# A change to a kernel

A Trainium2 kernel in Tile. Each change is traced through the code before it is run; then its result is given, and at the end why.

## The inputs

From the reference program:

~~~python
D_MODEL = 1024
BATCH = 1
SEQ = 1024
DEPTH = 2
CHUNK = 64
D_MIX = D_MODEL
D_RET = D_MIX // 2
D_SB = D_MIX - D_RET
RET_HEADS = 4
RET_HEAD_DIM = D_RET // RET_HEADS
SB_HEADS = 8
SB_HEAD_DIM = D_SB // SB_HEADS
Q_BLOCK = 128
ROPE_BASE = 10000.0
EPS = 1e-6
ADA_SCALE = 0.2
SPLIT_SIZES = [D_RET] * 4 + [D_SB] * 4
D_IN = sum(SPLIT_SIZES)
kernel_name = "hybrid_retention_stickbreaking_block"
_drawn_inputs = setup_inputs
def setup_inputs(seed: int = 0) -> dict:
    key = jax.random.key(seed)
    ks = jax.random.split(key, 8)
    f32 = jnp.float32
    x = jax.random.normal(ks[0], (BATCH, SEQ, D_MODEL), f32)
    c = jax.random.normal(ks[1], (BATCH, D_MODEL), f32)
    norm_g = 1.0 + 0.02 * jax.random.normal(ks[2], (DEPTH, D_MODEL), f32)
    w_ada = jax.random.normal(ks[3], (DEPTH, D_MODEL, 3 * D_MODEL), f32) * (ADA_SCALE * D_MODEL ** -0.5)
    b_ada = 0.02 * jax.random.normal(ks[4], (DEPTH, 3 * D_MODEL), f32)
    w_in = jax.random.normal(ks[5], (DEPTH, D_MODEL, D_IN), f32) * (D_MODEL ** -0.5)
    w_out = jax.random.normal(ks[6], (DEPTH, D_MIX, D_MODEL), f32) * (D_MIX ** -0.5)
    final_g = 1.0 + 0.02 * jax.random.normal(ks[7], (D_MODEL,), f32)
    return {"x": x, "c": c, "norm_g": norm_g, "w_ada": w_ada, "b_ada": b_ada,
            "w_in": w_in, "w_out": w_out, "final_g": final_g}
def setup_inputs(seed=0):
    import zlib
    import numpy as np
    out = dict(_drawn_inputs(seed))
    spreads = {}
    factors = {'norm_g': 8.0, 'b_ada': 3.616, 'final_g': 2.861}
    for name, (base, spread) in spreads.items():
        noise = np.random.default_rng([zlib.crc32(name.encode()), seed]).standard_normal(out[name].shape)
        drawn = base * np.exp(spread * noise) if base else spread * noise
        out[name] = __import__('jax').numpy.asarray(drawn.astype(out[name].dtype))
    for name, factor in factors.items():
        out[name] = (out[name] * factor).astype(out[name].dtype)
    return out
~~~

## The kernel

This version passes the check below.

~~~python
import math
from contextlib import ExitStack
import numpy as np
import concourse.bass as bass
import concourse.tile as tile
from concourse import mybir
from concourse._compat import with_exitstack
from concourse.masks import make_identity
F16 = mybir.dt.float16
BF16 = mybir.dt.bfloat16
F32 = mybir.dt.float32
AF = mybir.ActivationFunctionType
ALU = mybir.AluOpType
PSUM = bass.MemoryType.PSUM
DRAM = bass.MemoryType.DRAM
P = 128
S = 1024
D = 1024
DEPTH = 2
NK = D // P
NT = S // P
CH = 512
EPS = 1e-6
WS = 256.0
HS = 1.0
DS = 1.0 / (WS * HS)
AS = 256.0
def retention_constants():
    f = np.float32
    lg = np.log1p(-(f(2.0) ** (f(-5.0) - np.arange(4, dtype=f)))).astype(f)
    i = np.arange(P, dtype=f)
    m, c = i[:, None], i[None, :]
    same = (i[:, None] // 64) == (i[None, :] // 64)
    later = (c // 64) > (m // 64)
    scale = f(P ** -0.5)
    mask = np.zeros((P, 4, P), f)
    qdec = np.exp((i[:, None] + f(1.0)) * lg[None, :]).astype(np.float64)
    for h in range(4):
        dec = np.exp((np.abs(c - m) - (c + 1)).astype(np.float64) * lg[h])
        mask[:, h] = np.where(same | later, dec * np.exp((m - 127.0) * lg[h]), 0.0)
    kdec = (np.exp((f(127.0) - i)[:, None] * lg[None, :]) * scale).astype(f)
    bdec = [float(np.exp(f(P) * lg[h])) for h in range(4)]
    cols = np.concatenate([kdec * f(DS), EPS / qdec ** 2], 1).astype(f)
    return mask, cols, bdec
def rotary_constants():
    f = np.float32
    inv = (f(10000.0) ** (-np.arange(64, dtype=f) / f(64))).astype(f)
    ang = (np.arange(S, dtype=f)[:, None] * inv[None, :]).astype(f)
    cs = np.stack([np.cos(ang.astype(np.float64)), np.sin(ang.astype(np.float64))]) * DS
    return np.ascontiguousarray(
        cs.astype(f).reshape(2, NT, P, 64).transpose(2, 1, 0, 3)
    )
def diagonal_mask():
    i = np.arange(P)
    return np.where(i[None, :] < i[:, None], 0.0, -1e30).astype(np.float32)
MASK, COLS, BDEC = retention_constants()
class Engine:
    def __init__(self, flow, kind, real):
        self.flow, self.kind, self.real = flow, kind, real
    def __getattr__(self, name):
        real = getattr(self.real, name)
        def run(*args, **kw):
            ins_ = real(*args, **kw)
            outs = [kw.get("out", args[0] if args else None)]
            ins = [a for a in (*args[0 if "out" in kw else 1:], *(v for k, v in kw.items() if k != "out"))
                   if isinstance(a, bass.AP)]
            outs += [kw["accum_out"]] if "accum_out" in kw else []
            self.flow.note(self.kind, name, outs, ins)
            self.flow.log.append((ins_, self.kind, self.flow.st_, self.flow.clock[self.kind], outs[0].tensor.name))
        return run
class Flow:
    def __init__(self):
        self.clock = dict(pe=0.0, act=0.0, dve=0.0, pool=0.0, dma=0.0)
        self.streams = []
        self.done = {}
        self.ready = {}
        self.used = {}
        self.rings = {}
        self.big = set()
        self.bank = {}
        self.log = []
        self.end = 0.0
        self.n = 0
    def ring(self, tile, tag, bufs):
        r = self.rings.setdefault(tag, [])
        if len(r) >= bufs:
            self.used[tile.tensor.name] = self.used.get(r[-bufs], 0.0)
        r.append(tile.tensor.name)
        return tile
    def price(self, kind, name, outs, ins):
        n = outs[0].free_size()
        if kind == "pe":
            passes = 4 if ins[0].dtype == F32 else 1
            if name == "transpose":
                return 109 if passes == 4 else 64
            return max(n / 2.4, 30) * passes * (0.6 if outs[0].shape[0] == 64 else 1) + 2
        if kind == "act":
            scales = sum(1 for a in ins[1:] if a.free_size() == 1)
            return n / 1.2 + (51 if ins[0].space == PSUM else 93) + 93 * scales
        if kind == "dve":
            n = max([n] + [a.free_size() for a in ins])
            return (n + 65) / 0.96
        if kind == "pool":
            return (464 if name == "tensor_tensor" else 156) if n == 1 else 93 + 2.53 * n
        return outs[0].free_nbytes() * 128 / 360 + 50
    def part(self, a):
        name = a.tensor.name
        return (name, a.offset) if name in self.big else name
    def note(self, kind, name, outs, ins):
        t = self.clock[kind]
        for a in ins:
            t = max(t, self.ready.get(self.part(a), 0.0))
        for a in outs:
            t = max(t, self.used.get(a.tensor.name, 0.0))
        for a in (*ins, *outs):
            if a.space == PSUM:
                t = max([t] + [e + 60 for k, e in self.bank.get(a.tensor.name, {}).items() if k != kind])
        if kind == "dma":
            t = max(t, self.clock["pe"])
        e = t + self.price(kind, name, outs, ins)
        self.clock[kind] = e
        self.st_ = t
        for a in (*ins, *outs):
            if a.space == PSUM:
                self.bank.setdefault(a.tensor.name, {})[kind] = e
            if a.tensor.name not in self.big:
                self.used[a.tensor.name] = max(self.used.get(a.tensor.name, 0.0), e)
        e += 1900 if kind == "dma" else 60
        for a in outs:
            self.ready[self.part(a)] = max(self.ready.get(self.part(a), 0.0), e)
        self.end = e
    def mark(self, key):
        self.done[key] = self.end
    def spawn(self, rank, gen, needs=(), room=None, eng=None):
        self.n += 1
        self.streams.append([rank, self.n, gen, needs, room, eng, self.clock["pe"]])
    def at(self, s):
        rank, n, gen, needs, room, eng, t = s
        if room is not None and not room():
            return None
        for k in needs:
            if isinstance(k, bass.AP):
                t = max(t, self.ready[self.part(k)])
            elif k in self.done:
                t = max(t, self.done[k])
            else:
                return None
        if eng is not None:
            t = max(t, self.clock[eng] - 300)
        return t
    def run(self):
        while self.streams:
            can = [(t, s) for t, s in ((self.at(s), s) for s in self.streams) if t is not None]
            if not can:
                raise RuntimeError("no stream can go on: " + "; ".join(
                    f"{s[2].__name__} {[k for k in s[3] if isinstance(k, tuple)]}" for s in self.streams))
            ready = [s for t, s in can if t <= self.clock["pe"]]
            if ready:
                s = min(ready, key=lambda s: s[:2])
            else:
                t, s = min(can, key=lambda c: (c[0], c[1][0], c[1][1]))
                for m_ in self.streams:
                    if m_[0] == MAIN:
                        why = str([k[:2] if isinstance(k, tuple) else k.tensor.name for k in m_[3] if (self.done.get(k, 1e12) if isinstance(k, tuple) else self.ready[self.part(k)]) > self.clock["pe"]]) + (" room" if m_[4] is not None and not m_[4]() else "") + getattr(m_[2].gi_yieldfrom, "__name__", "")
                        self.why = getattr(self, "why", {}); self.why[why] = self.why.get(why, 0) + t - self.clock["pe"]
                self.clock["pe"] = t
            try:
                r = next(s[2])
            except StopIteration:
                self.streams.remove(s)
                continue
            r = r if isinstance(r, tuple) else (r,)
            s[3:6] = (*r, *((), None, None)[len(r):])
class Room:
    def __init__(self, n):
        self.n = n
    def has(self, n=1):
        return lambda: self.n >= n
DRAIN, FEED, RETAIN, NORM, ATTEND, ADAPT, MAIN = range(7)
@with_exitstack
def trunk(ctx: ExitStack, tc, x, c, norm_g, w_ada, b_ada, w_in, w_out, final_g,
          rot, rmask, rcols, dmask, out):
    nc = tc.nc
    flow = Flow()
    pe, act, dve, pool, sp = (Engine(flow, k, e) for k, e in (
        ("pe", nc.tensor), ("act", nc.scalar), ("dve", nc.vector), ("pool", nc.gpsimd), ("dma", nc.sync)))
    const = ctx.enter_context(tc.tile_pool(name="const", bufs=1))
    big = ctx.enter_context(tc.tile_pool(name="big", bufs=1))
    wk = ctx.enter_context(tc.tile_pool(name="wk", bufs=2))
    ps = ctx.enter_context(tc.tile_pool(name="ps", bufs=2, space=PSUM))
    dram = ctx.enter_context(tc.tile_pool(name="dram", bufs=1, space=DRAM))
    ctx.enter_context(tc.manual_schedule())
    N4 = 6
    room4, roomq, roomv, rooms = Room(N4), Room(2), Room(2), Room(2)
    roomr, roomw, rooma = Room(2), Room(2), Room(1)
    roomat, roomst, roomt, roomrot = Room(4), Room(3), Room(4), Room(2)
    def f4(name):
        return flow.ring(wk.tile([P, 1024], F32, tag="f4", bufs=N4, name=name), "f4", N4)
    def f2(name, tag="f2", bufs=4):
        return flow.ring(wk.tile([P, 512], F32, tag=tag, bufs=bufs, name=name), tag, bufs)
    def bank(name, tag="g", bufs=5):
        return flow.ring(ps.tile([P, 512], F32, tag=tag, bufs=bufs, name=name), tag, bufs)
    def apart(tile):
        flow.big.add(tile.tensor.name)
        return tile
    ident = const.tile([P, P], F32, name="ident")
    make_identity(nc, ident)
    identb = const.tile([P, P], BF16, name="identb")
    dve.tensor_copy(identb, ident)
    ones = const.tile([P, P], F32, name="ones")
    pool.memset(ones, 1.0)
    nhalf = const.tile([P, 1], F32, name="nhalf")
    pool.memset(nhalf, -0.5)
    x_v = x.rearrange("o (b p) d -> (o b) p d", p=P)
    out_v = out.rearrange("o (b p) d -> (o b) p d", p=P)
    x1 = dram.tile([NT, P, D], F32, name="x1")
    x2 = dram.tile([NT, P, D], F32, name="x2")
    c_sb = const.tile([P, NK], F32, name="c_sb")
    sp.dma_start(out=c_sb, in_=c.rearrange("o (p k) -> (o p) k", k=NK))
    rows = const.tile([64, P], F32, name="rows")
    sp.dma_start(out=rows[0:48], in_=b_ada.rearrange("l (r q) -> (l r) q", q=P))
    sp.dma_start(out=rows[48:64], in_=norm_g.rearrange("l (r q) -> (l r) q", q=P))
    c_act = const.tile([P, NK], F32, name="c_act")
    act.activation(c_act, c_sb, AF.Sigmoid)
    dve.tensor_mul(c_act, c_act, c_sb)
    bg = const.tile([P, 64], F32, name="bg")
    bgp = bank("bgp")
    pe.transpose(bgp[:, :64], rows, ident[:64, :64])
    dve.tensor_copy(bg, bgp[:, :64])
    rcols_sb = const.tile([P, 8], F32, name="rcols_sb")
    dmask_sb = const.tile([P, P], BF16, name="dmask_sb")
    def load_constants():
        d32 = f2("d32")
        sp.dma_start(out=d32[:, :P], in_=dmask)
        dve.tensor_copy(dmask_sb, d32[:, :P])
        sp.dma_start(out=rcols_sb, in_=rcols)
    shs = [const.tile([P, NK], F32, name=f"sh{l}") for l in range(DEPTH)]
    s1s = [const.tile([P, NK], F32, name=f"s1{l}") for l in range(DEPTH)]
    gates = {}
    def staged(srcs, use, ahead=2):
        sts = []
        for k in range(len(srcs)):
            while len(sts) < min(k + ahead + 1, len(srcs)):
                if len(sts) > k and not roomst.n:
                    break
                yield (), roomst.has()
                roomst.n -= 1
                st = f2("wst", "wst", 3)
                src = srcs[len(sts)]
                dst = st if len(src.shape) == 2 else st.rearrange("p (s q) -> p s q", s=4)
                sp.dma_start(out=dst, in_=src)
                sts.append(st)
            yield [sts[k]], None, "dve"
            yield from use(k, sts[k])
            roomst.n += 1
    def ada_half(l, third, hf):
        acc = f2("acc", "ada", 1)
        src = w_ada[l].rearrange("(p k) f -> p k f", k=NK)
        f0 = third * D + hf * 512
        def use(k, st):
            if k == 0:
                dve.tensor_scalar(acc, st, c_act[:, 0:1], None, op0=ALU.mult)
            else:
                dve.scalar_tensor_tensor(out=acc, in0=st, scalar=c_act[:, k:k + 1], in1=acc,
                                         op0=ALU.mult, op1=ALU.add)
            yield ()
        yield from staged([src[:, k, f0:f0 + 512] for k in range(NK)], use)
        yield [acc]
        return acc
    def modulation(l):
        for third, m in ((1, s1s[l]), (0, shs[l])):
            for hf in range(2):
                acc = yield from ada_half(l, third, hf)
                pt = bank("pm")
                for k in range(4):
                    pe.matmul(pt[:, k:k + 1], acc[:, k * P:(k + 1) * P], ones[:, 0:1],
                              start=True, stop=True)
                c0 = l * 24 + third * 8 + hf * 4
                dve.tensor_add(m[:, hf * 4:hf * 4 + 4], pt[:, :4], bg[:, c0:c0 + 4])
            if third == 1:
                dve.tensor_scalar(m, m, 1.0, HS, op0=ALU.add, op1=ALU.mult)
                dve.tensor_mul(m, m, bg[:, 48 + l * 8:48 + l * 8 + 8])
            else:
                dve.tensor_scalar(m, m, HS, None, op0=ALU.mult)
        flow.mark(("mod", l))
    def gate_rows(l):
        gate = wk.tile([P, D], F32, tag="gate", bufs=1, name="gate")
        sp.dma_start(out=gate, in_=b_ada[l:l + 1, 2 * D:3 * D].broadcast_to([P, D]))
        for hf in range(2):
            acc = yield from ada_half(l, 2, hf)
            pt = bank("pg")
            pe.matmul(pt, ones, acc, start=True, stop=True)
            gs = gate[:, hf * 512:(hf + 1) * 512]
            dve.tensor_add(gs, pt, gs)
        gates[l] = gate
        flow.mark(("gate", l))
    def adapt(l):
        yield from gate_rows(l)
        if l + 1 < DEPTH:
            yield from modulation(l + 1)
    def rstd_of(xt, junk):
        ss = wk.tile([P, 1], F32, tag="ss", bufs=4, name="ss")
        act.activation(junk, xt, AF.Square, accum_out=ss)
        ms = wk.tile([P, 1], F32, tag="ms", bufs=4, name="ms")
        pool.tensor_scalar(ms, ss, 1.0 / D, EPS, op0=ALU.mult, op1=ALU.add)
        r = wk.tile([P, 1], F32, tag="rs", bufs=4, name="rs")
        pool.tensor_tensor(out=r, in0=ms, in1=nhalf[:, 0:1], op=ALU.pow)
        return r
    def normalised(xt):
        xn = f4("xn")
        r = rstd_of(xt, xn)
        yield [r]
        act.mul(xn, xt, r[:, 0:1])
        return xn
    H = {}
    def h_chunk(l, ch, xns):
        if ch == 0:
            H[l] = (apart(big.tile([P, NK, S], F16, tag="hh", name="hh")),
                    apart(big.tile([P, NK, S], F16, tag="hl", name="hl")))
        hh, hl = H[l]
        for k in range(NK):
            yield xns, roomt.has(), "dve"
            roomt.n -= 1
            pt = bank("pht")
            for j in range(4):
                pe.transpose(pt[:, j * P:(j + 1) * P], xns[j][:, k * P:(k + 1) * P], ident)
            h32 = f2("h32")
            dve.tensor_scalar(h32, pt, s1s[l][:, k:k + 1], shs[l][:, k:k + 1],
                              op0=ALU.mult, op1=ALU.add)
            sl = slice(ch * CH, (ch + 1) * CH)
            flow.spawn(DRAIN, h_parts(l, ch, k, sl, h32), [h32])
        room4.n += 4
    def h_parts(l, ch, k, sl, h32):
        hh, hl = H[l]
        act.copy(hh[:, k, sl], h32)
        yield [hh[:, k, sl]]
        dve.tensor_sub(hl[:, k, sl], h32, hh[:, k, sl])
        flow.mark(("h", l, ch, k))
        roomt.n += 1
    W = {}
    def feed():
        for g, pieces in groups:
            yield (), roomw.has()
            roomw.n -= 1
            wh = apart(wk.tile([P, NK, 512], F16, tag="wh", bufs=2, name="wh"))
            wl = apart(wk.tile([P, NK, 512], F16, tag="wl", bufs=2, name="wl"))
            W[g] = (wh, wl)
            def use(k, st):
                act.mul(wh[:, k], st, WS)
                yield [wh[:, k]], None, "dve"
                dve.scalar_tensor_tensor(out=wl[:, k], in0=st, scalar=WS, in1=wh[:, k],
                                         op0=ALU.mult, op1=ALU.subtract)
                flow.mark(("w", g, k))
            yield from staged([pieces(k) for k in range(NK)], use)
    def in_pieces(l, first, off):
        src = w_in[l].rearrange("(k p) (s q) -> k p s q", p=P, s=8)
        return lambda k: src[k][:, first:first + 4, off:off + P]
    def out_pieces(l, hf):
        src = w_out[l].rearrange("(k p) f -> k p f", p=P)
        return lambda k: src[k][:, hf * 512:(hf + 1) * 512]
    groups = []
    for l in range(DEPTH):
        for i in range(4):
            groups.append((("P", l, i), in_pieces(l, 4, i * P)))
            groups.append((("R", l, i), in_pieces(l, 0, i * P)))
        for hf in range(2):
            groups.append((("O", l, hf), out_pieces(l, hf)))
    def three(acc, ah, al, bh, bl, keys):
        for k in range(NK):
            yield keys(k)
            pe.matmul(acc, ah(k), bh(k), start=(k == 0), stop=False)
            pe.matmul(acc, ah(k), bl(k), start=False, stop=False)
            pe.matmul(acc, al(k), bh(k), start=False, stop=(k == NK - 1))
    Y = {}
    Q = {}
    def stick_project(l, p):
        hh, hl = H[l]
        g = ("P", l, p)
        yield [("w", g, 0)], lambda: roomq.n >= 1 and roomv.n
        roomq.n -= 1
        roomv.n -= 1
        wh, wl = W[g]
        q2 = [apart(wk.tile([P, S], F16, tag="q2", bufs=4, name=f"q2{j}")) for j in range(2)]
        k2 = [apart(wk.tile([P, 2, S], F16, tag="k2", bufs=4, name=f"k2{j}")) for j in range(2)]
        vh = [apart(wk.tile([P, 4, P], F16, tag="vh", bufs=4, name=f"vh{j}")) for j in range(2)]
        vl = [apart(wk.tile([P, 4, P], F16, tag="vl", bufs=4, name=f"vl{j}")) for j in range(2)]
        sgs = [None, None]
        Q[l, p] = q2, k2, vh, vl, sgs
        def project(col, ch):
            acc = bank("acc", "pj", 2)
            cs = slice(col * P, (col + 1) * P)
            ts = slice(ch * CH, (ch + 1) * CH)
            yield from three(acc, lambda k: wh[:, k, cs], lambda k: wl[:, k, cs],
                             lambda k: hh[:, k, ts], lambda k: hl[:, k, ts],
                             lambda k: [("w", g, k), ("h", l, ch, k)])
            return acc
        def queries(col, ch, acc):
            ts = slice(ch * CH, (ch + 1) * CH)
            fl = wk.tile([P, 2, CH], F16, tag="fl", bufs=1, name="fl")
            act.mul(fl[:, 0], acc, DS)
            yield [fl]
            dve.scalar_tensor_tensor(out=fl[:, 1], in0=acc, scalar=DS, in1=fl[:, 0],
                                     op0=ALU.mult, op1=ALU.subtract)
            yield [fl]
            for j in range(2):
                rows_j = slice(64 * j, 64 * j + 64)
                for up in range(2):
                    rows_u = slice(64 * up, 64 * up + 64)
                    if col == 0:
                        sp.dma_start(out=q2[j][rows_u, ts], in_=fl[rows_j, up])
                    else:
                        sp.dma_start(out=k2[j][rows_u, :, ts], in_=fl[rows_j])
            flow.mark(("qk"[col], l, p, ch))
        def values(ch, acc):
            v32 = f2("v32", "v32", 2)
            act.mul(v32, acc, DS)
            yield [v32]
            pt = bank("pvt")
            for j in range(4):
                pe.transpose(pt[:, j * P:(j + 1) * P], v32[:, j * P:(j + 1) * P], ident)
            pv = pt.rearrange("p (j e) -> p j e", j=4)
            yield [pt]
            act.copy(vh[ch], pv)
            yield [vh[ch]]
            dve.tensor_sub(vl[ch], pv, vh[ch])
            flow.mark(("v", l, p, ch))
        def gates_of(ch, acc):
            yield (), roomt.has()
            roomt.n -= 1
            sig = f2("sig")
            act.activation(sig, acc, AF.Sigmoid, scale=DS)
            sg = wk.tile([P, CH], F32, tag="sgs", bufs=2, name="sg")
            yield [sig]
            dve.scalar_tensor_tensor(out=sg, in0=acc, scalar=DS, in1=sig, op0=ALU.mult, op1=ALU.mult)
            sgs[ch] = sg
            roomt.n += 1
            flow.mark(("sg", l, p, ch))
        for ch in range(2):
            for col in range(3):
                acc = yield from project(col, ch)
                flow.spawn(DRAIN, values(ch, acc) if col == 2 else queries(col, ch, acc), [acc])
            if ch == 0:
                flow.spawn(ATTEND, attend(l, p))
        for ch in range(2):
            acc = yield from project(3, ch)
            yield (), rooms.has()
            rooms.n -= 1
            flow.spawn(DRAIN, gates_of(ch, acc), [acc])
        roomw.n += 1
    def attend(l, p):
        yield (), rooma.has()
        rooma.n -= 1
        at = {}
        for b in range(NT):
            for j in range(2):
                ch = b // 4
                need = [(o, l, p, i) for i in range(ch + 1) for o in "qk"]
                yield need, room4.has(2)
                room4.n -= 2
                flow.spawn(ATTEND, head_block(l, p, b, j, at))
            if b == 0:
                flow.spawn(ATTEND, weigh(l, p, at))
    def head_block(l, p, b, j, at):
        q2, k2 = Q[l, p][:2]
        n = (b + 1) * P
        beta = f4("beta")
        keep = f4("keep")
        for s0 in range(0, n, 512):
            w = min(512, n - s0)
            z = bank("z")
            qb = q2[j][:, b * P:(b + 1) * P]
            pe.matmul(z[:, :w], qb, k2[j][:, 0, s0:s0 + w], start=True, stop=False)
            if s0 + w == n:
                pe.matmul(z[:, w - P:w], identb, dmask_sb, start=False, stop=False)
            pe.matmul(z[:, :w], qb, k2[j][:, 1, s0:s0 + w], start=False, stop=True)
            yield [z]
            act.activation(keep[:, s0:s0 + w], z[:, :w], AF.Sigmoid, scale=-0.125)
            act.activation(beta[:, s0:s0 + w], z[:, :w], AF.Sigmoid, scale=0.125)
            if s0 + w < n:
                yield (), None, "act"
        if b == NT - 1:
            roomq.n += 0.5
        yield [keep], None, "dve"
        kr = keep[:, :n][:, ::-1]
        dve.tensor_tensor_scan(out=kr, data0=kr, data1=kr, initial=1.0,
                               op0=ALU.mult, op1=ALU.bypass)
        yield [keep, beta], None, "dve"
        dve.scalar_tensor_tensor(out=beta[:, :n - 1], in0=beta[:, :n - 1], scalar=AS,
                                 in1=keep[:, 1:n], op0=ALU.mult, op1=ALU.mult)
        room4.n += 1
        keys = [("tr", l, p, *((b, 0) if j else (b - 1, 1)))] if b + j else []
        nt = (b + 4) // 4
        yield [beta, *keys], roomat.has(nt), "dve"
        roomat.n -= nt
        flow.mark(("tr", l, p, b, j))
        parts = []
        for g0 in range(0, b + 1, 4):
            m = min(4, b + 1 - g0)
            pt = bank("pat")
            for i in range(m):
                pe.transpose(pt[:, i * P:(i + 1) * P],
                             beta[:, (g0 + i) * P:(g0 + i + 1) * P], ident)
            ah = wk.tile([P, 512], F16, tag="ah", bufs=4, name="ah")
            al = wk.tile([P, 512], F16, tag="al", bufs=4, name="al")
            parts.append((ah, al))
            yield [pt]
            act.copy(ah[:, :m * P], pt[:, :m * P])
            yield [ah], None, "dve"
            dve.tensor_sub(al[:, :m * P], pt[:, :m * P], ah[:, :m * P])
        room4.n += 1
        at[b, j] = parts
        flow.mark(("at", l, p, b, j))
    def weigh(l, p, at):
        vh, vl, sgs = Q[l, p][2:]
        yh, yl = Y[l]
        for b in range(NT):
            yield [("at", l, p, b, 0), ("at", l, p, b, 1), ("v", l, p, b // 4)]
            if b % 4 == 0:
                av = bank("av", "av", 1)
            os = slice((b % 4) * P, (b % 4 + 1) * P)
            for sb in range(b + 1):
                i = slice((sb % 4) * P, (sb % 4 + 1) * P)
                for r in range(3):
                    for j in range(2):
                        ah, al = at[b, j][sb // 4]
                        v = (vh, vh, vl)[r]
                        a = (ah, al, ah)[r]
                        pe.matmul(av[64 * j:64 * j + 64, os], v[sb // 4][:, sb % 4, 64 * j:64 * j + 64],
                                  a[:, i], start=(sb == 0 and r == 0), stop=(sb == b and r == 2))
            roomat.n += 2 * ((b + 4) // 4)
            if b % 4 == 3:
                ch = b // 4
                if ch == 1:
                    roomv.n += 1
                yield [av, ("sg", l, p, ch)], roomt.has()
                roomt.n -= 1
                ts = slice(ch * CH, (ch + 1) * CH)
                y32 = f2("y32")
                dve.scalar_tensor_tensor(out=y32, in0=av, scalar=1.0 / AS, in1=sgs[ch],
                                         op0=ALU.mult, op1=ALU.mult)
                rooms.n += 1
                yield [y32]
                act.copy(yh[:, 4 + p, ts], y32)
                yield [yh[:, 4 + p, ts]]
                dve.tensor_sub(yl[:, 4 + p, ts], y32, yh[:, 4 + p, ts])
                roomt.n += 1
                flow.mark(("ys", l, p, ch))
        rooma.n += 1
    def retention_project(l, h):
        hh, hl = H[l]
        g = ("R", l, h)
        yield [("w", g, 0)]
        wh, wl = W[g]
        state = [None]
        mask = wk.tile([P, P], F32, tag="rmask", name="mask")
        sp.dma_start(out=mask, in_=rmask[:, h])
        for b in range(NT):
            ts = slice(b * P, (b + 1) * P)
            yield (), roomrot.has()
            roomrot.n -= 1
            turn = wk.tile([P, 2, 64], F32, tag="rot", bufs=2, name="turn")
            sp.dma_start(out=turn, in_=rot[:, b])
            acc = bank("acc", "pj", 2)
            yield from three(acc, lambda k: hh[:, k, ts], lambda k: hl[:, k, ts],
                             lambda k: wh[:, k], lambda k: wl[:, k],
                             lambda k: [("w", g, k), ("h", l, b // 4, k)])
            yield (), roomr.has()
            roomr.n -= 1
            flow.spawn(DRAIN, retain(l, h, b, acc, state, turn, mask), [acc, turn])
        roomw.n += 1
    def retain(l, h, b, acc, state, turn, mask):
        yh, yl = Y[l]
        ts = slice(b * P, (b + 1) * P)
        qk = acc[:, 0:256].rearrange("p (a f) -> p a f", a=4)
        gs = wk.tile([P, P], F32, tag="rg", bufs=2, name="rg")
        act.activation(gs, acc[:, 384:512], AF.Sigmoid, scale=DS)
        vd = wk.tile([P, P], F32, tag="rvd", name="rvd")
        act.mul(vd, acc[:, 256:384], rcols_sb[:, h:h + 1])
        yield [vd]
        t1 = wk.tile([P, 4, 64], F32, tag="rt1", bufs=1, name="t1")
        t2 = wk.tile([P, 4, 64], F32, tag="rt2", bufs=1, name="t2")
        cos = turn[:, 0:1, :].broadcast_to([P, 4, 64])
        sin = turn[:, 1:2, :].broadcast_to([P, 4, 64])
        dve.tensor_tensor(out=t1, in0=qk, in1=cos, op=ALU.mult)
        dve.tensor_tensor(out=t2, in0=qk, in1=sin, op=ALU.mult)
        roomrot.n += 1
        dve.scalar_tensor_tensor(out=gs, in0=acc[:, 384:512], scalar=DS, in1=gs,
                                 op0=ALU.mult, op1=ALU.mult)
        rk = wk.tile([P, 4, 64], F32, tag="rk", name="rk")
        pool.tensor_tensor(out=rk[:, 0::2], in0=t1[:, 0::2], in1=t2[:, 1::2], op=ALU.subtract)
        pool.tensor_tensor(out=rk[:, 1::2], in0=t1[:, 1::2], in1=t2[:, 0::2], op=ALU.add)
        rk_f = rk.rearrange("p a f -> p (a f)")
        yield [rk, vd]
        pt = bank("pqk")
        pe.transpose(pt[:, 0:P], rk_f[:, 0:P], ident)
        pe.transpose(pt[:, P:2 * P], rk_f[:, P:], ident)
        qkT = wk.tile([P, 2 * P], F32, tag="rqkT", name="rqkT")
        yield [pt]
        act.copy(qkT, pt[:, :2 * P])
        old = state[0]
        if b < NT - 1:
            pkv = bank("psc")
            pe.matmul(pkv[:, 0:P], rk_f[:, P:], vd, start=True, stop=True)
            new = wk.tile([P, P], F32, tag="rst", bufs=3, name="rst")
            yield [pkv]
            if b == 0:
                dve.tensor_copy(new, pkv[:, 0:P])
            else:
                dve.scalar_tensor_tensor(out=new, in0=old, scalar=BDEC[h], in1=pkv[:, 0:P],
                                         op0=ALU.mult, op1=ALU.add)
            state[0] = new
        yield [qkT]
        psc = bank("psc")
        pe.matmul(psc[:, 0:P], qkT[:, P:], qkT[:, 0:P], start=True, stop=True)
        sm = wk.tile([P, P], F32, tag="rsm", name="rsm")
        yield [psc]
        dve.tensor_mul(sm, psc[:, 0:P], mask)
        yield [sm] + ([old] if b else [])
        po = bank("po")
        if b > 0:
            pe.matmul(po[:, 0:P], qkT[:, 0:P], old, start=True, stop=False)
        pe.matmul(po[:, 0:P], sm, vd, start=(b == 0), stop=True)
        yield [po]
        st = wk.tile([P, 6], F32, tag="rbs", name="rbs")
        dve.bn_stats(out=st, in_=po[:, 0:P])
        mv = wk.tile([P, 2], F32, tag="rmv", name="rmv")
        dve.bn_aggr(out=mv, in_=st)
        ve = wk.tile([P, 1], F32, tag="rve", name="rve")
        pool.tensor_tensor(out=ve, in0=mv[:, 1:2], in1=rcols_sb[:, 4 + h:5 + h], op=ALU.add)
        rs = wk.tile([P, 1], F32, tag="rrs", name="rrs")
        pool.tensor_tensor(out=rs, in0=ve, in1=nhalf[:, 0:1], op=ALU.pow)
        y0 = wk.tile([P, P], F32, tag="ry0", name="ry0")
        dve.scalar_tensor_tensor(out=y0, in0=po[:, 0:P], scalar=mv[:, 0:1], in1=gs,
                                 op0=ALU.subtract, op1=ALU.mult)
        yield [rs, y0]
        act.mul(y0, y0, rs[:, 0:1])
        yield [y0]
        py = bank("py")
        pe.transpose(py[:, 0:P], y0, ident)
        yield [py]
        act.copy(yh[:, h, ts], py[:, 0:P])
        yield [yh[:, h, ts]]
        dve.tensor_sub(yl[:, h, ts], py[:, 0:P], yh[:, h, ts])
        flow.mark(("yr", l, h, b))
        roomr.n += 1
    def out_project(l, hf, xres, xnew, fg):
        yh, yl = Y[l]
        last = l == DEPTH - 1
        g = ("O", l, hf)
        fs = slice(hf * 512, (hf + 1) * 512)
        yield [("w", g, 0)]
        wh, wl = W[g]
        for t in range(NT):
            ts = slice(t * P, (t + 1) * P)
            if hf:
                yield (), room4.has(2)
                room4.n -= 2
                xt = f4("xt")
                sp.dma_start(out=xt[:, 0:512], in_=xnew[t][:, 0:512])
                sp.dma_start(out=xt[:, 512:], in_=xres[t][:, fs])
                xs = xt[:, 512:]
            else:
                xs = f2("xh", "v32", 2)
                sp.dma_start(out=xs, in_=xres[t][:, fs])
            acc = bank("acc", "pj", 2)
            yield from three(acc, lambda k: yh[:, k, ts], lambda k: yl[:, k, ts],
                             lambda k: wh[:, k], lambda k: wl[:, k],
                             lambda k: [("w", g, k), ("gate", l),
                                        ("yr", l, k, t) if k < 4 else ("ys", l, k - 4, t // 4)])
            flow.spawn(DRAIN, residual(l, hf, t, acc, xs, xt if hf else None, xnew, fg), [acc, xs])
        roomw.n += 1
    def residual(l, hf, t, acc, xs, xt, xnew, fg):
        fs = slice(hf * 512, (hf + 1) * 512)
        yield (), roomt.has()
        up = f2("up")
        dve.scalar_tensor_tensor(out=up, in0=acc, scalar=1.0 / WS, in1=gates[l][:, fs],
                                 op0=ALU.mult, op1=ALU.mult)
        dve.tensor_add(xs, xs, up)
        yield [xs]
        if hf == 0 or l + 1 < DEPTH:
            sp.dma_start(out=xnew[t][:, fs], in_=xs)
        if hf:
            flow.spawn(NORM, finish(l, t, xt, fg), [xt])
    xns = {}
    def finish(l, t, xt, fg):
        if l + 1 < DEPTH:
            xns[t] = yield from normalised(xt)
            room4.n += 1
            if t % 4 == 3:
                flow.spawn(NORM, h_chunk(l + 1, t // 4, [xns[t - 3 + j] for j in range(4)]),
                           [("mod", l + 1)])
        else:
            xn = f4("xn")
            r = rstd_of(xt, xn)
            yield [r]
            dve.scalar_tensor_tensor(out=xn, in0=xt, scalar=r[:, 0:1], in1=fg,
                                     op0=ALU.mult, op1=ALU.mult)
            room4.n += 2
            sp.dma_start(out=out_v[t], in_=xn)
    def layers():
        xres = x_v
        for l in range(DEPTH):
            last = l == DEPTH - 1
            Y[l] = (apart(big.tile([P, NK, S], F16, tag="yh", name="yh")),
                    apart(big.tile([P, NK, S], F16, tag="yl", name="yl")))
            yield [("h", l, 0, 0)]
            for i in range(4):
                yield from stick_project(l, i)
                if i == 0:
                    flow.spawn(ADAPT, adapt(l))
                yield from retention_project(l, i)
            fg = None
            if last:
                yield (), room4.has()
                room4.n -= 1
                fg = f4("fg")
                sp.dma_start(out=fg, in_=final_g.rearrange("(o d) -> o d", o=1).broadcast_to([P, D]))
            xnew = (x1, x2)[l]
            for hf in range(2):
                yield from out_project(l, hf, xres, xnew, fg)
            xres = xnew
    def start():
        for t in range(NT):
            yield (), room4.has(2)
            room4.n -= 2
            xt = f4("xt")
            sp.dma_start(out=xt, in_=x_v[t])
            yield [xt]
            xns[t] = yield from normalised(xt)
            room4.n += 1
            if t % 4 == 3:
                if t == 3:
                    yield from modulation(0)
                    flow.spawn(FEED, feed())
                yield from h_chunk(0, t // 4, [xns[t - 3 + j] for j in range(4)])
            if t == 3:
                load_constants()
    flow.spawn(NORM, start())
    flow.spawn(MAIN, layers())
    try:
        flow.run()
        import builtins; builtins.FLOW = flow
        print("model", flow.clock, {k: round(v / 1000, 1) for k, v in sorted(flow.why.items(), key=lambda x: -x[1])})
    except RuntimeError:
        print({k: v.n for k, v in dict(r4=room4, q=roomq, v=roomv, s=rooms, r=roomr, w=roomw, a=rooma, at=roomat, st=roomst).items()}, list(flow.done)[-5:])
        raise
_INS = ["x", "c", "norm_g", "w_ada", "b_ada", "w_in", "w_out", "final_g"]
def kernel(**inputs):
    import concourse.bacc as bacc
    from concourse.bass_utils import run_bass_kernel_spmd
    nc = bacc.Bacc("TRN2", target_bir_lowering=False, num_devices=1)
    arrays, args = {}, []
    consts = {"rot": rotary_constants(), "rmask": MASK, "rcols": COLS,
              "dmask": diagonal_mask()}
    for name in [*_INS, *consts]:
        a = np.ascontiguousarray(inputs[name] if name in inputs else consts[name])
        arrays[f"in_{name}_dram"] = a
        args.append(nc.dram_tensor(f"in_{name}_dram", a.shape, mybir.dt.from_np(a.dtype),
                                   kind="ExternalInput").ap())
    args.append(nc.dram_tensor("out_0_dram", (1, S, D), F32, kind="ExternalOutput").ap())
    with tile.TileContext(nc) as tc:
        trunk(tc, *args)
    r = run_bass_kernel_spmd(nc, [arrays], core_ids=[0])
    return r.results[0]["out_0_dram"]
~~~

## The check

Each version is built for the chip and then run in the instruction-level simulator with its race detector on. The run must end, and the outputs must be finite and agree with the reference within bounds. A version can fail by a data race, a semaphore race, a deadlock, NaN or inf, wrong values, a read of memory that it has not written, or a refusal by the build. The simulator fills memory that was never written with NaN and refuses most reads of bytes that still belong to an earlier tile. Tile gives a tile its slot at its first write; tiles of one tag take their slots in the order in which the code first writes them, while other ready work may be reordered; a deadlock over slots is found when the kernel is built. The race detector takes semaphore waits and drains, with what follows from them, as order. Queue order serves between TensorE's matmuls and transposes, except in the row-tile case below; on another engine it does not order a compute instruction's write after an earlier compute instruction's read, whatever the distance. It also counts as data races, when nothing orders them, two engines on one PSUM bank and 32-partition quadrant, reads included; two matmuls from different row tiles of one tiling mode into one bank and quadrant; and two Pool instructions in which different Q7 cores both read or both write the same 16 partitions, the cores being counted from each operand's start partition. A wait on an engine's compute instruction covers its earlier compute instructions. Most reads of SBUF or PSUM bytes last written under another tensor's name are refused, padding included.

## Change 1, to the kernel above

~~~diff
--- before.py
+++ after.py
@@ -22,8 +22,7 @@
 CH = 512
 EPS = 1e-6
 WS = 256.0
-HS = 1.0
-DS = 1.0 / (WS * HS)
+DS = 1.0 / WS
 AS = 256.0
 def retention_constants():
     f = np.float32
@@ -193,7 +192,7 @@
     N4 = 6
     room4, roomq, roomv, rooms = Room(N4), Room(2), Room(2), Room(2)
     roomr, roomw, rooma = Room(2), Room(2), Room(1)
-    roomat, roomst, roomt, roomrot = Room(4), Room(3), Room(4), Room(2)
+    roomat, roomst, roomt, roomrot, roomsl = Room(4), Room(3), Room(4), Room(2), Room(2)
     def f4(name):
         return flow.ring(wk.tile([P, 1024], F32, tag="f4", bufs=N4, name=name), "f4", N4)
     def f2(name, tag="f2", bufs=4):
@@ -227,6 +226,9 @@
     bgp = bank("bgp")
     pe.transpose(bgp[:, :64], rows, ident[:64, :64])
     dve.tensor_copy(bg, bgp[:, :64])
+    for l in range(DEPTH):
+        b1 = bg[:, l * 24 + 8:l * 24 + 16]
+        dve.tensor_scalar(b1, b1, 1.0, None, op0=ALU.add)
     rcols_sb = const.tile([P, 8], F32, name="rcols_sb")
     dmask_sb = const.tile([P, P], BF16, name="dmask_sb")
     def load_constants():
@@ -278,11 +280,9 @@
                 c0 = l * 24 + third * 8 + hf * 4
                 dve.tensor_add(m[:, hf * 4:hf * 4 + 4], pt[:, :4], bg[:, c0:c0 + 4])
             if third == 1:
-                dve.tensor_scalar(m, m, 1.0, HS, op0=ALU.add, op1=ALU.mult)
                 dve.tensor_mul(m, m, bg[:, 48 + l * 8:48 + l * 8 + 8])
-            else:
-                dve.tensor_scalar(m, m, HS, None, op0=ALU.mult)
-        flow.mark(("mod", l))
+        for k in range(NK):
+            flow.mark(("mod", l, k))
     def gate_rows(l):
         gate = wk.tile([P, D], F32, tag="gate", bufs=1, name="gate")
         sp.dma_start(out=gate, in_=b_ada[l:l + 1, 2 * D:3 * D].broadcast_to([P, D]))
@@ -294,6 +294,32 @@
             dve.tensor_add(gs, pt, gs)
         gates[l] = gate
         flow.mark(("gate", l))
+    def first_slice(i, scale, shift):
+        acc = f2("acc", "ada", 1)[:, 0:256]
+        for r in range(NK):
+            yield [scale], None, "dve"
+            if r == 0:
+                dve.tensor_scalar(acc, scale[:, r], c_act[:, 0:1], None, op0=ALU.mult)
+            else:
+                dve.scalar_tensor_tensor(out=acc, in0=scale[:, r], scalar=c_act[:, r:r + 1], in1=acc,
+                                         op0=ALU.mult, op1=ALU.add)
+        yield [acc, shift]
+        pt = bank("pm")
+        for k in range(2):
+            ks = slice(k * P, (k + 1) * P)
+            pe.matmul(pt[:, k:k + 1], acc[:, ks], ones[:, 0:1], start=True, stop=True)
+            for r in range(NK):
+                pe.matmul(pt[:, 2 + k:3 + k], shift[:, r, ks], c_act[:, r:r + 1],
+                          start=(r == 0), stop=(r == NK - 1))
+        two = slice(2 * i, 2 * i + 2)
+        s1, sh = s1s[0][:, two], shs[0][:, two]
+        yield [pt]
+        dve.tensor_add(s1, pt[:, 0:2], bg[:, 8:16][:, two])
+        dve.tensor_mul(s1, s1, bg[:, 48:56][:, two])
+        dve.tensor_add(sh, pt[:, 2:4], bg[:, 0:8][:, two])
+        for k in range(2):
+            flow.mark(("mod", 0, 2 * i + k))
+        roomsl.n += 1
     def adapt(l):
         yield from gate_rows(l)
         if l + 1 < DEPTH:
@@ -319,7 +345,7 @@
                     apart(big.tile([P, NK, S], F16, tag="hl", name="hl")))
         hh, hl = H[l]
         for k in range(NK):
-            yield xns, roomt.has(), "dve"
+            yield [*xns, ("mod", l, k)], roomt.has(), "dve"
             roomt.n -= 1
             pt = bank("pht")
             for j in range(4):
@@ -339,7 +365,7 @@
         roomt.n += 1
     W = {}
     def feed():
-        for g, pieces in groups:
+        for g, pieces in groups[1:]:
             yield (), roomw.has()
             roomw.n -= 1
             wh = apart(wk.tile([P, NK, 512], F16, tag="wh", bufs=2, name="wh"))
@@ -372,6 +398,10 @@
             pe.matmul(acc, ah(k), bl(k), start=False, stop=False)
             pe.matmul(acc, al(k), bh(k), start=False, stop=(k == NK - 1))
     Y = {}
+    def y_of(l):
+        if l not in Y:
+            Y[l] = [apart(big.tile([P, NK, S], F16, tag=t, name=t)) for t in ("yh", "yl")]
+        return Y[l]
     Q = {}
     def stick_project(l, p):
         hh, hl = H[l]
@@ -435,17 +465,40 @@
             sgs[ch] = sg
             roomt.n += 1
             flow.mark(("sg", l, p, ch))
-        for ch in range(2):
+        def drain(col, ch, acc):
+            f = (lambda: queries(col, ch, acc), lambda: queries(col, ch, acc),
+                 lambda: values(ch, acc), lambda: gates_of(ch, acc))[col]
+            flow.spawn(DRAIN, f(), [acc])
+        def begin():
+            accs = [bank("acc", "pj", 2), bank("acc", "pj", 2), bank("acc"), bank("acc")]
+            ts = slice(0, CH)
+            for k in range(NK):
+                yield [("w", g, k), ("h", l, 0, k)]
+                for col, acc in enumerate(accs):
+                    cs = slice(col * P, (col + 1) * P)
+                    pe.matmul(acc, wh[:, k, cs], hh[:, k, ts], start=(k == 0), stop=False)
+                    pe.matmul(acc, wh[:, k, cs], hl[:, k, ts], start=False, stop=False)
+                    pe.matmul(acc, wl[:, k, cs], hh[:, k, ts], start=False, stop=(k == NK - 1))
+                    if col < 3:
+                        yield ()
+            yield (), rooms.has()
+            rooms.n -= 1
+            for col, acc in enumerate(accs):
+                drain(col, 0, acc)
+        if p == 0:
+            yield from begin()
+            flow.spawn(ATTEND, attend(l, p))
+        for ch in range(p == 0, 2):
             for col in range(3):
                 acc = yield from project(col, ch)
-                flow.spawn(DRAIN, values(ch, acc) if col == 2 else queries(col, ch, acc), [acc])
-            if ch == 0:
+                drain(col, ch, acc)
+            if p and ch == 0:
                 flow.spawn(ATTEND, attend(l, p))
-        for ch in range(2):
+        for ch in range(p == 0, 2):
             acc = yield from project(3, ch)
             yield (), rooms.has()
             rooms.n -= 1
-            flow.spawn(DRAIN, gates_of(ch, acc), [acc])
+            drain(3, ch, acc)
         roomw.n += 1
     def attend(l, p):
         yield (), rooma.has()
@@ -512,7 +565,6 @@
         flow.mark(("at", l, p, b, j))
     def weigh(l, p, at):
         vh, vl, sgs = Q[l, p][2:]
-        yh, yl = Y[l]
         for b in range(NT):
             yield [("at", l, p, b, 0), ("at", l, p, b, 1), ("v", l, p, b // 4)]
             if b % 4 == 0:
@@ -534,6 +586,7 @@
                     roomv.n += 1
                 yield [av, ("sg", l, p, ch)], roomt.has()
                 roomt.n -= 1
+                yh, yl = y_of(l)
                 ts = slice(ch * CH, (ch + 1) * CH)
                 y32 = f2("y32")
                 dve.scalar_tensor_tensor(out=y32, in0=av, scalar=1.0 / AS, in1=sgs[ch],
@@ -569,7 +622,7 @@
             flow.spawn(DRAIN, retain(l, h, b, acc, state, turn, mask), [acc, turn])
         roomw.n += 1
     def retain(l, h, b, acc, state, turn, mask):
-        yh, yl = Y[l]
+        yh, yl = y_of(l)
         ts = slice(b * P, (b + 1) * P)
         qk = acc[:, 0:256].rearrange("p (a f) -> p a f", a=4)
         gs = wk.tile([P, P], F32, tag="rg", bufs=2, name="rg")
@@ -644,7 +697,7 @@
         flow.mark(("yr", l, h, b))
         roomr.n += 1
     def out_project(l, hf, xres, xnew, fg):
-        yh, yl = Y[l]
+        yh, yl = y_of(l)
         last = l == DEPTH - 1
         g = ("O", l, hf)
         fs = slice(hf * 512, (hf + 1) * 512)
@@ -687,8 +740,7 @@
             xns[t] = yield from normalised(xt)
             room4.n += 1
             if t % 4 == 3:
-                flow.spawn(NORM, h_chunk(l + 1, t // 4, [xns[t - 3 + j] for j in range(4)]),
-                           [("mod", l + 1)])
+                flow.spawn(NORM, h_chunk(l + 1, t // 4, [xns[t - 3 + j] for j in range(4)]))
         else:
             xn = f4("xn")
             r = rstd_of(xt, xn)
@@ -701,8 +753,6 @@
         xres = x_v
         for l in range(DEPTH):
             last = l == DEPTH - 1
-            Y[l] = (apart(big.tile([P, NK, S], F16, tag="yh", name="yh")),
-                    apart(big.tile([P, NK, S], F16, tag="yl", name="yl")))
             yield [("h", l, 0, 0)]
             for i in range(4):
                 yield from stick_project(l, i)
@@ -719,22 +769,54 @@
             for hf in range(2):
                 yield from out_project(l, hf, xres, xnew, fg)
             xres = xnew
+    def first_norm(t, xt):
+        xns[t] = yield from normalised(xt)
+        room4.n += 1
+        if t % 4 == 3:
+            flow.spawn(NORM, h_chunk(0, t // 4, [xns[t - 3 + j] for j in range(4)]))
+    def first_weights(k, st):
+        wh, wl = W[groups[0][0]]
+        act.mul(wh[:, k], st, WS)
+        yield [wh[:, k]], None, "dve"
+        dve.scalar_tensor_tensor(out=wl[:, k], in0=st, scalar=WS, in1=wh[:, k],
+                                 op0=ALU.mult, op1=ALU.subtract)
+        flow.mark(("w", groups[0][0], k))
+        roomst.n += 1
     def start():
-        for t in range(NT):
+        for t in range(4):
+            room4.n -= 1
+            xt = f4("xt")
+            sp.dma_start(out=xt, in_=x_v[t])
+            flow.spawn(NORM, first_norm(t, xt), [xt], room4.has())
+        src = w_ada[0].rearrange("(p k) f -> p k f", k=NK)
+        roomw.n -= 1
+        g, pieces = groups[0]
+        W[g] = [apart(wk.tile([P, NK, 512], F16, tag=t, bufs=2, name=t)) for t in ("wh", "wl")]
+        both = [big.tile([P, 2, NK, 256], F32, tag=t, name="ada") for t in ("yh", "yl")]
+        for i in range(4):
+            yield (), roomsl.has()
+            roomsl.n -= 1
+            halves = []
+            for j in range(2):
+                st = both[j][:, i % 2]
+                f0 = (1 - j) * D + i * 256
+                sp.dma_start(out=st, in_=src[:, :, f0:f0 + 256])
+                halves.append(st)
+            flow.spawn(FEED, first_slice(i, *halves), halves)
+            for k in (2 * i, 2 * i + 1):
+                yield (), roomst.has()
+                roomst.n -= 1
+                st = f2("wst", "wst", 3)
+                sp.dma_start(out=st.rearrange("p (s q) -> p s q", s=4), in_=pieces(k))
+                flow.spawn(FEED, first_weights(k, st), [st])
+        load_constants()
+        for t in range(4, NT):
             yield (), room4.has(2)
             room4.n -= 2
             xt = f4("xt")
             sp.dma_start(out=xt, in_=x_v[t])
-            yield [xt]
-            xns[t] = yield from normalised(xt)
-            room4.n += 1
-            if t % 4 == 3:
-                if t == 3:
-                    yield from modulation(0)
-                    flow.spawn(FEED, feed())
-                yield from h_chunk(0, t // 4, [xns[t - 3 + j] for j in range(4)])
-            if t == 3:
-                load_constants()
+            flow.spawn(NORM, first_norm(t, xt), [xt])
+        flow.spawn(FEED, feed())
     flow.spawn(NORM, start())
     flow.spawn(MAIN, layers())
     try:
~~~

### Trace

1. Hunks, in order.
- `HS` goes; `DS = 1.0 / WS`.
- New counter `roomsl = Room(2)`.
- DVE adds 1.0 to `bg` columns 8:16 and 32:40.
- `modulation` loses two `tensor_scalar` ops; marks become `("mod", l, k)`.
- New `first_slice`: tag `ada`, a `pm` bank of tag `g`, writes `s1s[0]`, `shs[0]`.
- `h_chunk` needs `("mod", l, k)`.
- `feed` skips `groups[0]`.
- `y_of` creates `yh`, `yl` lazily.
- `begin()` holds four accumulators, two `pj` and two `g`; the loops start at `p == 0`.
- `weigh`, `retain`, `out_project` call `y_of`.
- `finish` drops the `("mod", l + 1)` need; `layers` drops `Y[l]`.
- New `first_norm`, `first_weights`; `start` is rewritten, with `both` on tags `yh`, `yl`.

2. Constants. `DS` stays 1/256. For `third == 1`, `c0 = l*24 + 8 + hf*4` covers 8:16 (l=0) and 32:40 (l=1), exactly the columns that receive 1.0. The multiplications by `HS` = 1 were identities. Values agree.

3. `both`: [128, 2, 8, 256] F32 is 16 KiB per partition; `yh` is 8×1024×2 = 16 KiB. No growth. j=0 gives `f0 = D + i*256` (scale), j=1 gives `i*256` (shift), matching `first_slice(i, scale, shift)`. Trips i=0..3 use halves 0, 1, 0, 1. Can trip 2 overwrite half 0 before slice 0 is traced? `roomsl` goes 2→1→0, and returns only at the end of a slice. Slices take the earlier `n` first at equal rank, and slice 0's loads are traced first. If slice 1 began before slice 0 ended, two `ada` tiles with one buffer would be open: slice 0's `acc` is released by its matmuls, traced at `yield [acc, shift]`'s resumption, which need no later DVE work. Not cyclic. The first `y_of(0)` follows projections needing all `("h", 0, 0, k)`, hence all slices, so the tag passes on cleanly.

4. `first_slice` arithmetic. `pt[:, k]` = Σ over partitions of `acc`; `pt[:, 2+k]` = Σ_r `shift[:, r, ks]`ᵀ `c_act[:, r]`, both F32 in SBUF. Order in the bank: column 0 (start, stop), column 2 (r=0..7), column 1, column 3. The Trainium skill, "PSUM — Partial Sum Buffer", states that a first matmul clears written-bits and not data; each group ends before the next starts, so all four columns survive. i=3: `two` = 6:8, `bg` columns 14:16, 54:56, 6:8. Columns 0..7 of `s1s[0]`, `shs[0]` are all written, each before its mark.

5. `room4` at start. The first loop has no yield: 6→2 with four `xt`. `first_norm` is spawned with `room4.has()` but never decrements on entry; it executes `room4.n += 1` after `normalised`. The old count per tile was −2, +1. The new count for t<4 is −1, +1, so after four norms the counter reads 6 while four `xn` tiles are live. `h_chunk` then adds 4. The counter overstates free slots by four for the rest of the kernel.

6. Does the overcount bite at start? Slots: xt0..3 hold four, xn0 and xn1 take five and six, xn2 and xn3 need xt0 and xt1, each released after its own `act.mul`. If all four `Square` ops are traced before the first `act.mul`, ACT order is Square0..Square3, mul0. Square2 writes xn2, whose slot is freed only by mul0 (or mul1), behind it in the queue. `tc.manual_schedule()` is entered; its effect on queue order is not printed. In the model, `xt` ready times are spaced by 4096×128/360+50 ≈ 1506 ns, while Square costs ≈946, the Pool pair 156+464 plus 3×60: r0 is ready ≈1750 after xt0 when ACT is free. Order by time: Square0 (0), Square1 (1506), mul0 (≈1750), Square2 (3012). mul0 precedes Square2. mul0 occupies ACT 2512–3550 or so; r1 is ready ≈3250, Square3 at 4518 follows mul1. This opening is feasible.

7. The second loop of `start`. It is reached after i=3's loads, which need slices 0 and 1 finished and `first_weights` up to k=4 done; slices 2 and 3 are still outstanding, so chunk 0's `h_chunk` cannot have ended and xn0..3 are live. True free slots: 2. Counter: 6. `room4.has(2)` passes at t=4 (6→4), t=5 (→2), t=6 (→0), with no other need. So xt4, xt5, xt6 are written in that order: xt4 and xt5 take the two free slots, xt6 waits for xn0, released by the k=7 transposes of chunk 0. Then xn4 is first written after xt6 and waits for the next release, again an `xn` of chunk 0.

8. Does chunk 0 depend on anything behind those waits? The DMAs for slices and first weights precede xt6 on the SP queue. On ACT, Square4 is traced once xt4 is ready in the model. The DMA model time for xt4 follows slice 3's two loads (≈2960 each), two weight loads (≈780 each) and constants: about 3300 after slice 3's data. Slice 3 needs eight DVE ops of ≈334, after slice 2's, then matmuls (4 passes, 18×≈122) and three adds: marks 6, 7 come at least about 5000 after its data. So Square4 is traced before `h_chunk` k=6, 7. If ACT keeps trace order, Square4 blocks `act.copy(hh...)` for k=6, 7. The k=6, 7 transposes need only a `g` bank; their `h32` needs `f2` slots (four), freed by earlier `h_parts`; `roomt` admits four open. Those of k≤3 must be ahead of Square4, or the banks suffice: five `g` banks, two held by `begin`. PE order matters too: `begin`'s matmuls for k are traced after `h_parts` k, so any `h_parts` k≤5 traced after Square4, followed by `begin` k before transposes k=7, closes a cycle. `first_weights` k=6,7 `act.mul` may likewise fall behind Square4. A cycle here is possible, not proven.

9. Afterwards. Once xn0..3 free: xt4..6, xn4..6, then xt7, xn7 as muls release `xt`; counter ends at 10 against 6 slots. `attend` takes 2 per `head_block`, so up to five blocks are open, ten tiles. A `beta` is released only after its transposes, traced after scan, `roomat` and the previous block's `tr`. Five blocks (those of b=0 and b=1 and the first of b=2) can be spawned at once with the same needs, and several may trace their z matmul and sigmoids before any transposes. The fourth block's `act.activation(keep...)` needs a seventh slot, freed by block 0's `keep` (DVE only); `beta` needs an eighth, block 1's `keep`; the fifth block takes block 2's and 3's. With `xt`/`xn` of t≥4 or, at layer 1, `finish` tiles live, slack shrinks. In `out_project` hf=1, counter 10 lets `xt` loads run up to three deep beside four `xn` waiting for `h_chunk`, whose transposes sit on PE behind main matmuls; the `xt` DMA blocks the SP queue ahead of `residual`'s stores. Tiles first written out of ring order raise the cycle risk further.

10. `begin`. PSUM tags: g 5, pj 2, av 1, unchanged at 8. Two `g` held leave three for `pht`, `pm`. Each accumulator has its own bank; `start` at k=0. `range(True, 2)` yields ch=1 only; `rooms` is taken once per chunk. Chunk 0's four columns are all drained.

11. Weighing. Values, shapes, operands and space close. The one defect is step 5: the `f4` counter runs four above the six slots, and the counters exist to keep trace order feasible. Steps 8 and 9 give several places for a slot cycle under kept queue order. No data fault arises, since Tile orders slot reuse. The forecast is a deadlock over `f4` slots, found at build; a pass remains possible if the modelled order avoids each cycle.

Verdict before the run: it deadlocks (chance of passing: 30 in 100).

### Result

The version deadlocked.

~~~text
DeadlockException: Deadlock detected!
Tile xt_315 (needed by I-316, InstDMACopy from kernel.py::62) is waiting for a slot of tag 'f4' of pool 'wk' (bufs=6); all of that tag's slots are held by xn_126, xn_133, xn_141, xn_149, xt_311, xt_313.
If the tiles on a line above must be live at the same time, raise bufs= for their tag or give some of them another tag.
  line 843, in kernel: with tile.TileContext(nc) as tc:
~~~

## Trying a fix

Step 7, on the count of step 5: `xt_315` is the third load of the second loop, t=6; `xn_126`, `xn_133`, `xn_141`, `xn_149` are chunk 0's tiles, `xt_311` and `xt_313` t=4 and 5. `first_norm` must take a place for its `xn` when t is below 4.

~~~diff
--- before.py
+++ after.py
@@ -771,4 +771,6 @@
             xres = xnew
     def first_norm(t, xt):
+        if t < 4:
+            room4.n -= 1
         xns[t] = yield from normalised(xt)
         room4.n += 1
~~~

After four norms the counter reads 2, so t=4 takes both places and t=5 waits for `h_chunk` to return four. Later counts then match six slots. At the start, two norms may be open, and each returns one place for the next. The risk is the delayed `feed`, which now follows chunk 0's release, or a second slot cycle that the overcount hid. Chunk 0 itself needs only `groups[0]`, so a pass is likelier. Chance of passing: 77 in 100.

The patched version deadlocked.

~~~text
DeadlockException: Deadlock detected!
Tile fl_557 (needed by I-558, InstActivation from kernel.py::62) is waiting for a slot of tag 'fl' (without tag= or offset=, a tile's tag is its name) of pool 'wk' (bufs=1); all of that tag's slots are held by fl_555.
If the tiles on a line above must be live at the same time, raise bufs= for their tag or give some of them another tag.
  line 845, in kernel: with tile.TileContext(nc) as tc:
~~~

### A second try, on top of the first

The first fault is gone: `xt_315` no longer stops. The message now names tag `fl`, whose one slot `fl_555` holds while `fl_557` waits. The change's `begin` spawns `queries` for columns 0 and 1 together. Each traces `act.mul(fl[:, 0], ...)` before a yield, so the second can stand on ACT before the first's DVE operation and DMAs are traced. It waits for those DMAs; they likely stand on SP behind a load whose slot is freed by a later ACT operation. Formerly a whole projection separated two such drains. A repair can admit one `fl` owner until its DMAs are traced. The two `pj` banks have the same slip: `project(0, 1)` may claim a third `acc` before a drain, so `begin` should await both marks, which `attend` needs anyway.

~~~diff
--- before.py
+++ after.py
@@ -194,4 +194,5 @@
     roomr, roomw, rooma = Room(2), Room(2), Room(1)
     roomat, roomst, roomt, roomrot, roomsl = Room(4), Room(3), Room(4), Room(2), Room(2)
+    roomfl = Room(1)
     def f4(name):
         return flow.ring(wk.tile([P, 1024], F32, tag="f4", bufs=N4, name=name), "f4", N4)
@@ -426,4 +427,6 @@
             return acc
         def queries(col, ch, acc):
+            yield (), roomfl.has()
+            roomfl.n -= 1
             ts = slice(ch * CH, (ch + 1) * CH)
             fl = wk.tile([P, 2, CH], F16, tag="fl", bufs=1, name="fl")
@@ -442,4 +445,5 @@
                         sp.dma_start(out=k2[j][rows_u, :, ts], in_=fl[rows_j])
             flow.mark(("qk"[col], l, p, ch))
+            roomfl.n += 1
         def values(ch, acc):
             v32 = f2("v32", "v32", 2)
@@ -486,4 +490,5 @@
             for col, acc in enumerate(accs):
                 drain(col, 0, acc)
+            yield [("q", l, p, 0), ("k", l, p, 0)]
         if p == 0:
             yield from begin()
~~~

Every access of one `fl` is now traced before the next tile's first write, so this slot wait always points backwards. The two marks likewise free both `pj` banks first. No tile grows, and neither drain needs the main stream, so the new waits can end. The remaining risk is another cycle, over the two extra `g` banks that `begin` holds or over the `f2` slots, which the first two deadlocks hid. Chance of passing: 69 in 100.

The patched version passed the check.

The pass confirms that the count and the serialised drains together make the build feasible; the patched version was not run on a chip. It cures both faults. The route through a load on SP was inferred, since the message names only the `fl` slot. `roomfl` and the wait on both marks were not tested alone, and the wait may be more order than needed. With it the main stream traces no matmul of `project(0, 1)` until both marks are set. Issuing the two drains in turn inside `begin` would be another place.

## Why change 1 failed

The rule comes from the code: a normalised tile costs two `f4` slots, one for `xt` and one for `xn`, and one comes back after `normalised`. The old `start` held to it with `room4.n -= 2` for every t, and it traced each norm in its own stream before the next load, so `room4` never promised a slot whose tile still had an access to be traced.

The second fault has its own rule. If a tile's first write is traced before the last access of the tile whose slot it takes, the wait points forward, and queues that keep trace order can close a cycle. With one buffer that earlier tile is simply the last one. Tracing the last access first is the safe order; a forward wait deadlocks only where the release in turn stands behind the waiting write. `fl` has `bufs=1` and no counter. Before the change the time of the next column's projection kept two `queries` drains apart. `begin` ends four columns together and removed that distance. The slot's release hangs on `dma_start` lines that come two yields after `act.mul`.

On a chip. The build stops while the instructions are being ordered, so no program exists and nothing reaches a chip.

The trace in hindsight. Steps 5 and 7 decided the first fault, and both hold.

Step 6 is false at "Square costs ≈946": `accum_out=ss` enters `ins` and counts as a scale, so the price is 853 + 93 + 93 ≈ 1039. "r0 is ready ≈1750" is therefore ≈1840, "r1 is ready ≈3250" is ≈3345, and mul0 occupies ACT from ≈2545 to ≈3585; the order of events stands. Step 8 is false at "three adds": `first_slice` ends with two `tensor_add` and one `tensor_mul`, which at equal size have the same price, so its estimate stands.

Steps 6 and 8 rested on the unprinted effect of `tc.manual_schedule()`. The first result settles step 8's "possible, not proven": the deadlock comes there, though its route is not named. Step 9's later cycles were not reached.

Step 11 is false at "The one defect is step 5". Step 10 counted the PSUM banks of `begin` and noted that all four columns are drained, but not that two of those drains share the single `fl` slot. With the `f4` count mended, the next run stopped on that slot, and the patched version passed.

To carry over. When a loop that takes and returns units of a hand-kept slot counter is split into spawned streams, recount takes against returns per tile on every path. Then compare the counter with the tiles of that tag still live at the next gate that reads it. Where streams that used to start apart are now spawned together, check also the tags that have no counter.
